# A change to a kernel

A Trainium2 kernel in raw Bass. Each change is traced through the code before it is run; then its result is given, and at the end why.

## The inputs

From the reference program:

~~~python
D_MODEL = 1024
BATCH = 1
SEQ = 1024
DEPTH = 1
DEC_BATCH = 8
DEC_SEQ = 4
PAST_LEN = 2048
PAGE_SIZE = 128
EPS = 1e-6
ROPE_THETA = 10000.0
N_MEM = 256
WINDOW = 128
A_HD = 64
A_HEADS = D_MODEL // 128
A_KV = A_HEADS // 4
A_GROUP = A_HEADS // A_KV
A_SCALE = A_HD ** -0.5
B_HEADS = D_MODEL // 256
B_DK = 128
B_DV = 128
CONV_W = 4
GDN_CHUNK = 64
B_CONV_CH = B_HEADS * (2 * B_DK + B_DV)
C_HEADS = 4
C_HD = 128
N_BRANCH = 3
BRANCH_W = A_HEADS * A_HD
D_FF = ((8 * D_MODEL + 3 * 256 - 1) // (3 * 256)) * 256
kernel_name = 'hybrid_swa_sink_gdn_memxattn_step'
_drawn_inputs = setup_inputs
def setup_inputs(seed: int = 0) -> dict:
    key = jax.random.key(seed)
    ks = jax.random.split(key, 26)
    f32 = jnp.float32
    def nrm(k, shape, scale):
        return jax.random.normal(k, shape, f32) * scale
    def gain(k, n):
        return 1.0 + 0.05 * jax.random.normal(k, (n,), f32)
    n_in = int(sum(_in_sizes()))
    dt = jnp.exp(jax.random.uniform(ks[13], (B_HEADS,), f32, math.log(1e-3), math.log(1e-1)))
    return {
        'x_prompt': nrm(ks[0], (BATCH, SEQ, D_MODEL), 1.0),
        'x_sample': nrm(ks[1], (DEC_BATCH, DEC_SEQ, D_MODEL), 1.0),
        'mem_prompt': nrm(ks[2], (BATCH, N_MEM, D_MODEL), 1.0),
        'state_win_k': nrm(ks[3], (DEC_BATCH, WINDOW, A_KV, A_HD), 1.0),
        'state_win_v': nrm(ks[4], (DEC_BATCH, WINDOW, A_KV, A_HD), 1.0),
        'state_conv': nrm(ks[5], (DEC_BATCH, CONV_W - 1, B_CONV_CH), 1.0),
        'state_rec': nrm(ks[6], (DEC_BATCH, B_HEADS, B_DK, B_DV), 0.5),
        'cache_mem_k': nrm(ks[7], (DEC_BATCH, N_MEM, C_HEADS, C_HD), 1.0),
        'cache_mem_v': nrm(ks[8], (DEC_BATCH, N_MEM, C_HEADS, C_HD), 1.0),
        'ln_mix_pre': gain(ks[9], D_MODEL),
        'w_in': nrm(ks[10], (D_MODEL, n_in), D_MODEL ** -0.5),
        'attn_sink': nrm(ks[11], (A_HEADS,), 0.5),
        'gdn_conv_w': nrm(ks[12], (CONV_W, B_CONV_CH), CONV_W ** -0.5),
        'gdn_a_log': jnp.log(jax.random.uniform(ks[14], (B_HEADS,), f32, 1.0, 16.0)),
        'gdn_dt_bias': dt + jnp.log(-jnp.expm1(-dt)),
        'gdn_norm_w': gain(ks[15], B_DV),
        'ln_mem': gain(ks[16], D_MODEL),
        'w_mem_kv': nrm(ks[17], (D_MODEL, 2 * C_HEADS * C_HD), D_MODEL ** -0.5),
        'w_branch': nrm(ks[18], (N_BRANCH, BRANCH_W, D_MODEL), BRANCH_W ** -0.5),
        'w_out': nrm(ks[19], (D_MODEL, D_MODEL), D_MODEL ** -0.5),
        'ln_mix_post': gain(ks[20], D_MODEL),
        'ln_ffn_pre': gain(ks[21], D_MODEL),
        'w_ffn_in': nrm(ks[22], (D_MODEL, 2 * D_FF), D_MODEL ** -0.5),
        'w_ffn_out': nrm(ks[23], (D_FF, D_MODEL), D_FF ** -0.5),
        'ln_ffn_post': gain(ks[24], D_MODEL),
    }
def setup_inputs(seed=0):
    import zlib
    import numpy as np
    out = dict(_drawn_inputs(seed))
    spreads = {}
    factors = {'attn_sink': 7.238}
    for name, (base, spread) in spreads.items():
        noise = np.random.default_rng([zlib.crc32(name.encode()), seed]).standard_normal(out[name].shape)
        drawn = base * np.exp(spread * noise) if base else spread * noise
        out[name] = jnp.asarray(drawn.astype(out[name].dtype))
    for name, factor in factors.items():
        out[name] = (out[name] * factor).astype(out[name].dtype)
    return out
~~~

## The kernel

This version passes the check below. Parts that the changes do not touch are left out, as marked.

~~~python
from contextlib import ExitStack
import numpy as np
import concourse.bass as bass
from concourse import mybir
F32 = mybir.dt.float32
F32R = mybir.dt.float32r
BF16 = mybir.dt.bfloat16
ALU = mybir.AluOpType
ACT = mybir.ActivationFunctionType
AX = mybir.AxisListType
P = 128
D = 1024
KT = D // P
SEQ, DB, DS = 1024, 8, 4
NS = DB * DS
N = SEQ + NS
CH = N // 3
MEM = 256
WIN = 128
AH, AKV, AHD = 8, 2, 64
BH = 4
# ... lines 22 to 32 left out
def constants():
# ... lines 34 to 48 left out
    half = AHD // 2
# ... lines 50 to 67 left out
def build(nc, io):
    ctx = ExitStack()
    def sb(name, shape, dt=F32, on=None):
        return (on or ctx).enter_context(nc.sbuf_tensor(name, shape, dt))
# ... lines 72 to 119 left out
    g_mm = sem("g_mm")
# ... lines 121 to 170 left out
    UC = units(NPB)
# ... lines 172 to 208 left out
    rw_mm, rw_cp, rw_st, rw_in, ks_ok, r_ok = (sem(n) for n in "rw_mm rw_cp rw_st rw_in ks_ok r_ok".split())
    e_tk, e_tv, e_kk, e_kq, e_ks, e_x0, e_y, e_xx, e_xt, e_u, e_o1, e_sp, e_o2, e_ot = (
        sem("e_" + n) for n in "tk tv kk kq ks x0 y xx xt u o1 sp o2 ot".split())
    kd_ok, vb_ok, dec_ok, dm_ok, kq_ok, at_st, al_ok = (sem(n) for n in "kd_ok vb_ok dec_ok dm_ok kq_ok at_st al_ok".split())
    c_x, c_xt, c_y, vn_ok, c_o1, c_o, c_s, c_ob = (
        sem(n) for n in "c_x c_xt c_y vn_ok c_o1 c_o c_s c_ob".split())
# ... lines 215 to 217 left out
    a_s, a_mx, a_nm, a_sk, a_e, a_t, a_pt, a_v, av_ok = (
        sem(n) for n in "a_s a_mx a_nm a_sk a_e a_t a_pt a_v av_ok".split())
# ... lines 220 to 235 left out
        return par[:, q, bass.ds(t, 1), :]
    cE = ExitStack()
    tlo = sb("tlo", [3 + NS, 12 * P], on=cE)
    wkT = sb("wkT", [P, DB, P], on=cE)
# ... lines 240 to 268 stand in the diff
    f_in = sem("f_in")
    f_pe, f_ac, f_dv = sem("f_pe"), sem("f_ac"), sem("f_dv")
    m_in = [sem("m_in0"), sem("m_in1")]
    m_kt, m_ka, m_kd, m_sc = sem("m_kt"), sem("m_ka"), sem("m_kd"), sem("m_sc")
    g_up, g_ad = sem("g_up"), sem("g_ad")
    f_st = sem("f_st")
    s_in = pad0
    LOAD_G = {0: 18, 1: 19, 2: 20, 5: 21, 9: 22, 10: 23}
    PE_E = ("out", "win_kt0", "bcast", "win_kt1", "x0", "new_sc", "mem_rows", "y", "win_rows", "xt", "mem_pt", "u_w",
            "win_pt", "w_q_s", "vn", "win_o", "o", "sumsq", "mem_o")
    AC_E = ("kv_out", "new_out", "tail_out", "wkT0", "dec", "rq", "wkT1", "mem_s", "x0", "win_s", "y", "mem_exp",
            "win_exp", "win_sk", "mem_p", "win_p", "vn", "sq", "root")
    DV_E = ("ug", "d0", "d1", "d2", "d3", "mr", "kb", "kd", "vb", "dcm", "at0", "at", "kq", "x_", "xt0", "at1", "eg",
            "el", "mem_mx", "mem_nm", "win_m0", "win_m1", "win_mx", "win_nx", "win_nm", "win_sk", "mem_rd", "mem_n",
            "xt", "win_dn", "win_rd", "win_n", "uT", "wT", "vT", "qe", "vm0", "win_c0", "win_c1", "win_o0", "win_o1",
            "o_", "s_e", "n0", "n1", "n2", "oq", "oz", "n3", "o_z", "vm1", "mem_o")
    PEn, ACn, DVn = (lambda s: PE_E.index(s) + 1), (lambda s: AC_E.index(s) + 1), (lambda s: DV_E.index(s) + 1)
# ... lines 286 to 289 left out
    UD = UC + 72
    UO = UD + 72
    UF = UO + 24
    ORDER = (0, 1, 2)
    aS.close()
    cD = ExitStack()
    actD = sb("actD", [P, 2, KT, N], F32R, on=cD)
    cB = ExitStack()
    brw = sb("brw", [P, 4, N], on=cB)
    cB.close()
    cR = ExitStack()
# ... lines 301 to 303 left out
    accT = sb("accT", [P, KT, N], on=cD)
    cG = ExitStack()
    gat = sb("gat", [P, 2, 2, N], on=cG)
    prd = sb("prd", [P, 2, CH], on=cG)
    cG.close()
# ... lines 309 to 312 left out
    cX = ExitStack()
    xs2 = sb("xs2", [P, 2, D], on=cX)
    cX.close()
    sg = sb("sg", [P, N], on=cD)
    fr = sb("fr", [P, N], on=cD)
    cD.close()
    xf = sb("xf", [P, NT + 1, D], on=cD)
    cD.close()
    s_x1 = dram("s_x1", [NT + 1, P, D])
    b_in = sem("b_in")
    b_hi, b_lo = sem("b_hi"), sem("b_lo")
# ... lines 324 to 326 left out
    q_mx = sem("q_mx")
    r_in = [sem("r_in0"), sem("r_in1")]
    t_tr, t_sq, t_ms, t_rt, t_rd, t_y, t_x1 = (sem("t_" + n) for n in "tr sq ms rt rd y x1".split())
    t_xst = [sem("t_xst0"), sem("t_xst1")]
    u_sq, u_ms, u_rt, u_rd, u_xs, u_tr, u_hi, u_lo = (sem("u_" + n) for n in "sq ms rt rd xs tr hi lo".split())
    f_sg, f_fr, f_hi, f_lo = sem("f_sg"), sem("f_fr"), sem("f_hi"), sem("f_lo")
    o_mm, o_ad = sem("o_mm"), sem("o_ad")
    wbv = io["w_branch"]
    wov = io["w_out"].rearrange("(k p) n -> p k n", p=P)
    wfv = io["w_ffn_in"].rearrange("(k p) n -> p k n", p=P)
    wgv = io["w_ffn_out"].rearrange("(f p) n -> f p n", p=P)
# ... lines 338 to 343 stand in the diff
        slot, turn = t % 4, 16 * (t // 4) + 16
        return (r_in + q_in)[slot], turn if slot < 2 else 96 + turn
    def add_row(eng, t, slot, rows):
        eng.wait_ge(t_y, 2 + t + 1)
# ... lines 348 to 356 left out
    def _(sp):
        sp.sem_inc(x_nm, 2)
        sp.sem_inc(y_st[0], 16)
        sp.sem_inc(y_st[1], 16)
# ... lines 361 to 400 left out
        sp.dma_start(s_kv.rearrange("a p n -> p a n")[:, :, 0:WIN], st[:, 0:2, :]).then_inc(p_in, 16)
# ... lines 402 to 430 left out
        def load_tile(t, b):
            def cols(src, w=P):
# ... lines 433 to 435 left out
            sp.dma_start(gin[:, b, 4:12, :], cols(s_qkv[4:12])).then_inc(l_in["kv"][b], 16)
            sp.dma_start(awin[:, b], cols(s_kv, 2 * WIN)).then_inc(l_in["win"][b], 16)
            sp.dma_start(mbf[:, b], io["k_swa"][bass.ds(t, 1)].rearrange("a q s -> (a q) s").bitcast(BF16)).then_inc(l_in["win"][b], 16)
            for v in range(2):
                rows = slice(64 * v, 64 * v + 64)
                sp.dma_start(qz[rows, b, 4 * v:4 * v + 4, :], cols(s_qa)[rows]).then_inc(l_in["qa"][b], 16)
            sp.dma_start(gin[:, b, 0:4, :], cols(s_qkv[0:4])).then_inc(l_in["q"][b], 16)
            sp.dma_start(ain[:, b], cols(s_qc)).then_inc(l_in["qc"][b], 16)
            sp.dma_start(gin[:, b, 12:16, :], cols(s_z)).then_inc(l_in["z"][b], 16)
# ... lines 445 to 470 left out
        sp.sem_inc(c_ob, 1)
# ... lines 472 to 485 left out
        def load_wb(j):
# ... lines 487 to 489 left out
            dst = slab(raw, n % 2)
            for h in range(2):
                if ORDER[j // 4] == 0:
                    sp.dma_start(dst[64 * h:64 * h + 64], src.rearrange("(v g d) n -> v d g n", v=2, g=4)[h]).then_inc(w_in[n % 2], 16)
# ... lines 494 to 500 stand in the diff
            m = 8 * ORDER[j // 4] + 2 * (j % 4)
            sp.dma_start(gat[:, j % 2], s_gate[m:m + 2].rearrange("n p t -> p n t")).then_inc(q_in[j % 2], 16)
        sp.wait_ge(c_ob, 2 + NT - 1)
        sp.wait_ge(ob_st, 16 + 16 * NT)
# ... lines 505 to 508 left out
        cols = lambda src, n: src.rearrange("n p t -> p n t")[:, :, n:]
        sp.dma_start(lkv[:], s_kv.rearrange("n p t -> p n t")[:, :, SEQ:SEQ + WIN]).then_inc(f_in, 16)
        sp.dma_start(ext[:, 0:2, :], cols(s_kv, WIN + SEQ)).then_inc(f_in, 16)
        sp.dma_start(dq[:, 0:12, :], cols(s_qkv, SEQ)).then_inc(f_in, 16)
        sp.dma_start(dq[:, 12:16, :], cols(s_z, SEQ)).then_inc(f_in, 16)
        sp.dma_start(da[:, 0:4, :], cols(s_qa, SEQ)).then_inc(f_in, 16)
        sp.dma_start(da[:, 4:8, :], cols(s_qc, SEQ)).then_inc(f_in, 16)
        def store_tail():
            sp.wait_ge(f_ac, ACn("tail_out"))
            sp.dma_start(io["conv_prompt"][0], tlo[0:3, :]).then_inc(f_st, 16)
            for b in range(DB):
                sp.dma_start(io["conv_sample"][b], tlo[4 + DS * b:7 + DS * b, :]).then_inc(f_st, 16)
        def store_new(v):
            dst, pdst = (("win_k_sample", "win_k_prompt"), ("win_v_sample", "win_v_prompt"))[v]
            sp.wait_ge(f_ac, ACn("new_out"))
            sp.dma_start(io[pdst][0].rearrange("s v d -> s (v d)"), kvo[:, 0, v, :]).then_inc(f_st, 16)
            for b in range(DB):
                sp.dma_start(io[dst][b, WIN - DS:WIN].rearrange("s v d -> s (v d)"), kvo[DS * b:DS * b + DS, 1, v, :]).then_inc(f_st, 16)
        for x in range(2 * DB):
            b, name = x % DB, "cache_mem_k" if x < DB else "cache_mem_v"
            sp.wait_ge(m_kt, 2 * x + 2)
            sp.dma_start(ck[:, x % 2], io[name][b].rearrange("(t s) h d -> s t (h d)", s=P)).then_inc(m_in[x % 2], 16)
# ... lines 531 to 533 left out
            if x == 3:
                sp.wait_ge(c_s, 1 + NT)
                sp.dma_start(io["rec_prompt"][0].rearrange("h k v -> k h v"), st[:]).then_inc(f_st, 16)
# ... lines 537 to 540 left out
            if x == 7:
                for b in range(DB):
                    sp.dma_start(sd[:, b], io["state_rec"][b].rearrange("h k v -> k h v")).then_inc(s_in, 16)
        def store_dec(f, name):
            sp.wait_ge(f_dv, DVn(name))
            sp.dma_start(cols(s_br[4 * f:4 * f + 4], SEQ), dob[:, f]).then_inc(f_st, 16)
        store_dec(0, "win_o1")
        load_wb(0)
        sp.wait_ge(f_st, 16 * (1 + 2 * (1 + DB) + 1 + DB + 1))
# ... lines 550 to 562 stand in the diff
        for j in range(12):
            if j + 2 < 12:
                load_wb(j + 2)
                load_q(j + 2)
            if j in (0, 4):
                load_br(j // 4 + 1)
        for m in range(8):
# ... lines 570 to 576 stand in the diff
            sp.wait_ge(w_lo, n + 1)
            for h in range(2):
                sp.dma_start(raw[:, slot, 4 * h:4 * h + 4, :], view[:, 4 * h:4 * h + 4, bass.ds(col, P)]).then_inc(w_in[slot], 16)
        def load_fo(n, slot, f):
# ... lines 581 to 590 left out
        for src, dst in (("state_win_k", "win_k_sample"), ("state_win_v", "win_v_sample")):
            sp.dma_start(io[dst][:, 0:WIN - DS].rearrange("b s v d -> b (s v d)"),
                         io[src][:, DS:WIN].rearrange("b s v d -> b (s v d)")).then_inc(o_st, 16)
        load_f(NPF, NPF % 2, wfv, 0)
        load_f(NPF + 1, (NPF + 1) % 2, wfv, FF)
        sp.sem_inc(t_xst[0], 16)
        sp.sem_inc(t_xst[1], 16)
# ... lines 598 to 616 left out
        sp.wait_ge(g_mm, 6 + UF + 6 * NF)
# ... lines 618 to 633 left out
    def _(pool):
        pool.sem_inc(w_lo, 2)
# ... lines 636 to 638 left out
        def split_at(n, slot, landed, done):
            pool.wait_ge(w_in[slot], landed)
            pool.wait_ge(g_mm, done)
# ... lines 642 to 644 left out
            pool.tensor_tensor(wsp[:, slot, 1], raw[:, slot], wsp[:, slot, 0].bitcast(F32),
                               ALU.subtract).then_inc(w_lo, 1)
        def split(n, slot, landed):
            split_at(n, slot, landed, 6 + units(n - 1))
# ... lines 649 to 659 left out
        pool.sem_inc(dm_ok, 1)
# ... lines 661 to 706 left out
    def _(pe):
        pe.sem_inc(g_mm, 6)
        pe.sem_inc(ss_mm, 1)
# ... lines 710 to 717 left out
        def gemm(n, slot, m=P, chunks=range(3)):
            pe.wait_ge(w_lo, n + 3)
            for c in chunks:
# ... lines 721 to 726 left out
                mm.then_inc(g_mm, 1)
# ... lines 728 to 757 left out
        for j in range(8):
# ... lines 759 to 765 left out
            mm.then_inc(g_mm, 1)
# ... lines 767 to 948 left out
        pe.sem_inc(m_kt, 4)
        pe.sem_inc(m_sc, 1)
# ... lines 951 to 968 left out
        pe.wait_ge(f_dv, DVn("d3"))
# ... lines 970 to 988 left out
        pe.wait_ge(f_dv, DVn("el"))
# ... lines 990 to 1015 left out
        def update(j):
            half, h = divmod(j, 4)
            pe.wait_ge(f_dv, DVn(f"vm{half}"))
            if j >= 3:
                pe.wait_ge(g_ad, j - 2)
            pe.matmul(psum[:, (3, 5, 4)[j % 3], :], dkd[:, h, :], vnm[:, h], start=True, stop=True).then_inc(g_up, 1)
# ... lines 1022 to 1027 left out
        pe.wait_ge(f_dv, DVn("xt0"))
# ... lines 1029 to 1048 left out
        pe.wait_ge(f_dv, DVn("at1"))
# ... lines 1050 to 1064 left out
        pe.wait_ge(f_dv, DVn("mem_n"))
# ... lines 1066 to 1068 left out
        pe.wait_ge(f_dv, DVn("xt"))
# ... lines 1070 to 1074 left out
        pe.wait_ge(f_dv, DVn("win_n"))
# ... lines 1076 to 1082 left out
        pe.wait_ge(f_dv, DVn("wT"))
# ... lines 1084 to 1094 left out
        pe.wait_ge(f_dv, DVn("vT"))
# ... lines 1096 to 1109 left out
        pe.wait_ge(f_dv, DVn("qe"))
# ... lines 1111 to 1117 left out
        mm = pe.matmul(psum[:, 7, 3 * P:4 * P], ones, dsq[:], start=True, stop=True)
        done(mm, "sumsq")
        pe.wait_ge(f_dv, DVn("win_o1"))
# ... lines 1121 to 1141 left out
        pe.sem_inc(o_mm, 48)
        passes = ((0, 0), (0, 1), (1, 0))
        for j in range(12):
            n, a4 = NPD + j, 4 * ((j // 4) % 2)
            pe.wait_ge(w_lo, n + 3)
            for half in range(2):
# ... lines 1148 to 1155 stand in the diff
                    mm.then_inc(g_mm, 1)
        def full_chunk(slot, c, bank=None):
            bank = c if bank is None else bank
            for k in range(KT):
                for q, (a, h) in enumerate(passes):
                    mm = pe.matmul(psum[:, bank, 0:CH], wsp[:, slot, a, k, :], actD[:, h, k, CH * c:CH * c + CH],
                                   start=(k == 0 and q == 0), stop=(k == KT - 1 and q == 2))
            mm.then_inc(g_mm, 1)
# ... lines 1164 to 1170 stand in the diff
            mm.then_inc(g_mm, 1)
        for m in range(8):
            n = NPO + m
# ... lines 1174 to 1180 stand in the diff
                mm = pe.transpose(psum[0:rows, 2 * slot + k // 4, P * (k % 4):P * (k % 4) + P], accT[:, k, col:col + rows], ident)
            mm.then_inc(t_tr, 1)
        def turn_back(t, slot, rows):
            pe.wait_ge(u_xs, 2 + t + 1)
# ... lines 1185 to 1200 left out
        def in_panel(n, slot, read, before, chunks=range(3)):
# ... lines 1202 to 1252 left out
    def _(act):
        act.sem_inc(g_ev, 3)
        act.sem_inc(y_a, 2)
# ... lines 1256 to 1262 left out
        def hi_x(n, slot, rows, dst, col):
            act.wait_ge(x_tr, n + 1)
            act.activation(dst[:, 0, :, bass.ds(col, rows)],
                           psum[:, 3 + 2 * slot:5 + 2 * slot, :].rearrange("p b (k t) -> p (b k) t", t=P)[:, :, 0:rows],
                           ACT.Copy).then_inc(x_hi, 1)
# ... lines 1268 to 1282 left out
        act.activation(scT[:].rearrange("p n c -> p (n c)"), psum[:, 7, 0:336], ACT.Copy).then_inc(sc_c, 1)
# ... lines 1284 to 1288 left out
        def evac_conv(n, slot):
# ... lines 1290 to 1292 left out
            for c in range(3):
                act.wait_ge(g_mm, 6 + 3 * n + c + 1)
                w = CH if c < 2 else SEQ - 2 * CH
                if c == 2:
                    act.activation(by_step(cv[:, slot, 3 + SEQ:])[:, :, 3:7], by_step(psum[:, 2, w:CH]), ACT.Copy)
                    act.activation(cv[:, slot, 3 + CH * c:3 + CH * c + w], psum[:, c, 0:w], ACT.Copy).then_inc(cv_in, 1)
                    act.activation(tail[:, bass.ds(n, 1), :].rearrange("p a t -> p (a t)"),
                                   psum[:, 2, w - 3:CH], ACT.Copy).then_inc(g_ev, 1)
                else:
                    act.activation(cv[:, slot, 3 + CH * c:3 + CH * c + w], psum[:, c, 0:w], ACT.Copy).then_inc(g_ev, 1)
# ... lines 1303 to 1322 left out
        def copy_row(n, dst_of, func, before=None):
            for c in range(3):
                act.wait_ge(g_mm, 6 + 3 * n + c + 1)
# ... lines 1326 to 1337 left out
        act.activation(ssq[0:NS, :, NT:NT + 1], ssps[0:NS, :, NT:NT + 1], ACT.Copy).then_inc(ssq_ok, 1)
        for n in range(B_A, B_VA):
            act.wait_ge(y_d, (3, 4)[n - B_A] if n < B_A + 2 else YD(n - 2))
            for c in range(3):
                act.wait_ge(g_mm, 6 + 3 * n + c + 1)
# ... lines 1343 to 1351 left out
        for c in range(3):
            act.wait_ge(g_mm, 6 + 3 * n + c + 1)
            act.activation(y2[0:8, 0, CH * c:CH * c + CH], psum[0:8, c, 0:CH], ACT.Copy).then_inc(g_ev, 1)
        act.wait_ge(y_d, YD(B_K))
        for j in range(8):
            act.wait_ge(g_mm, 6 + units(B_MEM + j) + 1)
            dst = mkT[:, j, :] if j < 4 else y[:, (j - 4) // 2, MEM * (j % 2):MEM * (j % 2) + MEM]
            act.activation(dst, psum[:, j % 3, 0:MEM], ACT.Copy).then_inc(g_ev, 1)
            if j == 0:
                act.wait_ge(mt, 1)
                act.activation(ba[:, 0:NT, :], psum[:, 5, 0:8 * NT].rearrange("p (t c) -> p t c", c=8), ACT.Copy)
                act.activation(ba[0:NS, NT, :], psum[0:NS, 5, 8 * NT:8 * NT + 8], ACT.Copy).then_inc(mc, 1)
# ... lines 1364 to 1373 left out
            if j == 6:
# ... lines 1375 to 1381 left out
                act.activation(gcm[:], psum[:, 5, 0:32].rearrange("p (t h) -> p t h", h=BH), ACT.Copy).then_inc(rw_cp, 1)
                act.wait_ge(pp, 11)
                act.activation(rr[:, 1], rr[:, 0], ACT.Sqrt).then_inc(pa, 1)
        for s in range(2):
            for v in range(2):
                j = 2 * s + v
                act.wait_ge(mt, 1 + j + 1)
                act.activation(mout[:, s, :] if v == 0 else mv[:, s, :], psum[:, 5 + j % 2, :], ACT.Copy).then_inc(mc, 1)
        act.wait_ge(rw_mm, 1)
        act.activation(rowt[:].rearrange("n x i -> n (x i)"), psum[0:BH * NT, 7, 0:2 * P], ACT.Copy).then_inc(rw_cp, 1)
        for c in range(3):
            act.sem_inc(gs_st[c], 16)
        act.sem_inc(a_st[0], 16)
        act.sem_inc(a_st[1], 16)
        act.sem_inc(a_pt, 1)
# ... lines 1397 to 1399 left out
        act.activation(idb[:], ident, ACT.Copy).then_inc(st0, 1)
        act.activation(snk[:, 1, :], snk[:, 0, :], ACT.Copy, scale=-1.0).then_inc(st0, 1)
        def act_tile(i, b):
            t = 2 * i + b
            def copy(waits, dst, src, done):
                act.wait_ge(*waits)
                act.activation(dst, src, ACT.Copy).then_inc(done, 1)
# ... lines 1407 to 1465 left out
        for x in range(2):
            act.dma_start(wkv[:, x], io[("state_win_k", "state_win_v")[x]].rearrange("b s v d -> s b (v d)")).then_inc(f_in, 16)
        act.dma_start(dmk[:], io["k_dmask"]).then_inc(f_in, 16)
        act.sem_inc(m_ka, 1)
# ... lines 1470 to 1474 left out
        def gates(*chunks):
            for x in chunks:
                c, u = x % 3, UC + 48 + x
                act.wait_ge(gs_st[c], 16 * (16 + x // 3) + 16)
                act.wait_ge(g_mm, 6 + u + 1)
                act.activation(gst[:, c], psum[:, c, 0:CH], ACT.Copy).then_inc(g_ev, 1)
                act.wait_ge(g_ev, 3 + u + 1)
                act.dma_start(s_gate[16 + x // 3][:, CH * c:CH * c + CH], gst[:, c]).then_inc(gs_st[c], 16)
# ... lines 1483 to 1495 left out
        for b in range(DB):
            act.wait_ge(m_kt, 4 + 2 * b + 1)
            act.wait_ge(m_sc, b + 1)
            act.activation(ckT[:, 0:2, :].rearrange("p h k -> p (h k)"), psum[:, 3, :], ACT.Copy).then_inc(m_ka, 1)
            if b in (0, 2, 3, 4, 6, 7):
                gates((5, 0, 6, 7, 8, 0, 9, 10)[b])
        act.wait_ge(m_sc, 1 + DB)
        fdone(act.activation(flat(mS[:]), psum[:, 5, 0:256], ACT.Copy), "mem_s")
        copy_e("x0", flat(dxx[:]), psum[0:Dn, 3, 0:P], "x0")
        gates(11)
        act.wait_ge(f_pe, PEn("new_sc"))
        for v in range(2):
            act.activation(sS[:, v, :], psum[:, (4, 7)[v], 0:P], ACT.Copy)
            mm = act.activation(sS[0:Dn, 2 + v, :], psum[0:Dn, (4, 7)[v], 256:256 + P], ACT.Copy)
        fdone(mm, "win_s")
        copy_e("y", flat(dyy[:]), psum[0:Dn, 3, P:2 * P], "y")
        act.wait_ge(f_dv, DVn("mem_nm"))
        fdone(act.activation(mR[:], psum[:, 6, 0:256], ACT.Exp, scale=P ** -0.5, bias=dsm[:, 1:2], accum_out=dsm[:, 2:3]), "mem_exp")
        gates(12)
        act.wait_ge(f_dv, DVn("win_nm"))
        for v in range(2):
            mm = act.activation(sR[:, v, :], sR[:, v, :], ACT.Exp, scale=AHD ** -0.5, bias=dsm[:, 6 + v:7 + v], accum_out=dsm[:, 8 + v:9 + v])
        fdone(mm, "win_exp")
        act.wait_ge(f_dv, DVn("win_sk"))
        fdone(act.activation(dsm[:, 12:14], dsm[:, 10:12], ACT.Exp), "win_sk")
        gates(13)
        copy_e("mem_p", flat(mS[:]), psum[:, 6, 0:256], "mem_pt")
        act.wait_ge(f_pe, PEn("win_pt"))
        act.activation(flat(sS[:, 0:2, :]), psum[:, 5, 0:256], ACT.Copy)
        fdone(act.activation(flat(sS[0:Dn, 2:4, :]), psum[0:Dn, 5, 256:512], ACT.Copy), "win_p")
        gates(14, 15, 16, 17)
        copy_e("vn", flat(dvn[:]), psum[0:Dn, 4, :], "vn")
        gates(18)
        act.wait_ge(f_dv, DVn("o_"))
        fdone(act.activation(dsq[:], dqe[:], ACT.Square), "sq")
# ... lines 1531 to 1558 stand in the diff
        def rows_psum(slot, rows):
            return psum[0:rows, 2 * slot:2 * slot + 2, :].rearrange("p b n -> p (b n)")
        def norm1(t, slot, rows):
            act.wait_ge(t_tr, t + 1)
            act.activation(jk[0:rows, slot, :], rows_psum(slot, rows), ACT.Square, accum_out=ns[0:rows, slot, 0, 0:1]).then_inc(t_sq, 1)
# ... lines 1564 to 1572 left out
        def hi_back(t, slot, rows, col):
            act.wait_ge(u_tr, t + 1)
            act.activation(actD[:, 0, :, bass.ds(col, rows)],
                           psum[:, 4:6, :].rearrange("p b (k t) -> p (b k) t", t=P)[:, :, 0:rows], ACT.Copy).then_inc(u_hi, 1)
# ... lines 1577 to 1585 left out
        act.wait_ge(b_in, 96)
# ... lines 1587 to 1593 left out
        def gt_panel(u, i, banks=(0, 1, 2)):
            for c, bank in enumerate(banks):
                act.wait_ge(g_mm, 6 + UF + u + c + 1)
# ... lines 1597 to 1599 left out
        act.sem_inc(f_hi, 3)
        def hi_f(i, fs):
            act.wait_ge(o_mm, 24 * i + 24)
            for c in range(3):
                act.wait_ge(f_fr, 3 + 3 * i + c + 1)
                act.activation(fT[:, fs, 0, CH * c:CH * c + CH], fr[:, CH * c:CH * c + CH], ACT.Copy).then_inc(f_hi, 1)
# ... lines 1606 to 1622 left out
    def _(dve):
        dve.sem_inc(x_lo, 2)
        dve.sem_inc(cv_st, 16)
# ... lines 1626 to 1634 left out
        def lo_x(n, slot, rows, dst, col):
            dve.wait_ge(x_hi, n + 1)
            src = psum[:, 3 + 2 * slot:5 + 2 * slot, :].rearrange("p b (k t) -> p (b k) t", t=P)[:, :, 0:rows]
            dve.tensor_tensor(dst[:, 1, :, bass.ds(col, rows)], src, dst[:, 0, :, bass.ds(col, rows)].bitcast(F32),
                              ALU.subtract).then_inc(x_lo, 1)
# ... lines 1640 to 1678 left out
        for n in range(B_A, B_VA):
# ... lines 1680 to 1682 left out
            dve.tensor_tensor(cv[:, n % 2, 0:N], cv[:, n % 2, 0:N], rope[:, 1, :], ALU.mult).then_inc(y_d, 1)
            dve.wait_ge(y_d, YD(n) - 1)
            dve.tensor_tensor(y2[:, n % 2, :], y2[:, n % 2, :], cv[:, n % 2, 0:N], ALU.add).then_inc(y_d, 1)
        dve.sem_inc(kq_ok, 1)
        dve.sem_inc(al_ok, 1)
        dve.sem_inc(c_o, 1)
        dve.sem_inc(c_s, 1)
        dve.sem_inc(av_ok, 1)
        dve.sem_inc(ob_st, 16)
# ... lines 1692 to 1728 left out
        def dve_tile(i, b):
# ... lines 1730 to 1733 left out
            for step in TILE:
# ... lines 1735 to 1744 left out
                elif step == "KK":
# ... lines 1746 to 1756 left out
                    dve.tensor_tensor(xt[:], bc_h(ident), xt[:], ALU.subtract).then_inc(at_st, 1)
# ... lines 1758 to 1760 left out
                elif step == "KS":
# ... lines 1762 to 1764 left out
                    dve.tensor_tensor(vb[:], vb[:], ks[:], ALU.subtract).then_inc(r_ok, 1)
# ... lines 1766 to 1799 left out
                elif step[0] == "X":
                    l = step[1]
                    if l < 6:
                        dve.wait_ge(e_xx, 5 * t + l)
                        dve.tensor_tensor(xx[:], xx[:], head4(5), ALU.subtract).then_inc(c_x, 1)
                    dve.wait_ge(e_xt, 6 * t + l)
                    dve.tensor_tensor(xt[:], xt[:], head4(7), ALU.subtract).then_inc(c_xt, 1)
                    if l < 5:
                        level(l + 2)
                elif step[0] == "S":
                    j = step[1]
                    cols = slice(2 * j, 2 * j + 2)
                    dve.wait_ge(a_s, 6 * t + j + 1)
                    dve.tensor_reduce(asm[:, S_MX, cols], psum[:, 3, :].rearrange("p (a k) -> p a k", a=2), AX.X, ALU.max).then_inc(a_mx, 1)
                    dve.wait_ge(a_mx, 6 * t + j + 1)
                    if j < 4:
                        dve.scalar_tensor_tensor(out=asm[:, S_NM, cols], in0=asm[:, S_MX, cols], scalar=-A_SC[j],
                                                 in1=snk[:, 1, cols], op0=ALU.mult, op1=ALU.min).then_inc(a_nm, 1)
                        dve.wait_ge(a_nm, 6 * t + j + 1)
                        dve.tensor_tensor(asm[:, S_SK, cols], asm[:, S_NM, cols], snk[:, 0, cols], ALU.add).then_inc(a_sk, 1)
                    else:
                        dve.tensor_scalar(asm[:, S_NM, cols], asm[:, S_MX, cols], -A_SC[j], None, ALU.mult).then_inc(a_nm, 1)
# ... lines 1822 to 1832 left out
                elif step[0] == "D":
                    f = step[1]
                    cols, heads, w = ((slice(0, 8), 8, AHD), (slice(8, 12), 4, P))[f]
                    if f == 0:
                        dve.wait_ge(a_es, t + 1)
                        dve.tensor_tensor(asm[:, S_DEN, cols], asm[:, S_SM, cols], asm[:, S_ES, cols], ALU.add).then_inc(a_dn, 1)
                    else:
                        dve.tensor_copy(asm[:, S_DEN, cols], asm[:, S_SM, cols]).then_inc(a_dn, 1)
                    dve.wait_ge(a_dn, 4 * t + 2 * f + 1)
                    dve.reciprocal(asm[:, S_RD, cols], asm[:, S_DEN, cols]).then_inc(a_dn, 1)
                    dve.wait_ge(a_dn, 4 * t + 2 * f + 2)
                    dve.wait_ge(av_ok, 6 * t + (5, 7)[f])
                    if f == 0:
                        o = oat[:, 0, :].rearrange("p (g v d) -> p g v d", g=4, v=2)
                        rd = asm[:, S_RD, cols].rearrange("p (v g) -> p g v", v=2).unsqueeze(3).to_broadcast([P, 4, 2, w])
                    else:
                        o = oat[:, 1, :].rearrange("p (h d) -> p h d", d=w)
                        rd = asm[:, S_RD, cols].unsqueeze(2).to_broadcast([P, heads, w])
                    dve.tensor_tensor(o, o, rd, ALU.mult).then_inc(a_on, 1)
        for i in range(4):
            for b in range(2):
# ... lines 1854 to 1859 stand in the diff
        own = lambda name: dve.wait_ge(f_dv, DVn(name))
        dP = lambda q: par[0:Dn, q, NT, :].unsqueeze(2).to_broadcast([Dn, BH, NS])
        dW = lambda q: par[0:Dn, q, NT, :].unsqueeze(2).to_broadcast([Dn, BH, P])
        bD = lambda ap: ap.unsqueeze(1).to_broadcast([Dn, BH, NS])
# ... lines 1864 to 1873 left out
        f("kd", dve.tensor_tensor(dkd[:], psum[0:Dn, 3, :].rearrange("p (h i) -> p h i", h=BH), dW(Q_KD), ALU.mult))
        f("vb", dve.tensor_tensor(dvb[:], psum[0:Dn, 4, :].rearrange("p (h i) -> p h i", h=BH), dW(Q_BETA), ALU.mult))
# ... lines 1876 to 1886 left out
        f("xt0", dve.tensor_tensor(dxt[:], idd, dxt[:], ALU.subtract))
# ... lines 1888 to 1944 left out
        for v in range(2):
            rows = slice(64 * v, 64 * v + 64)
            f(f"win_c{v}", dve.tensor_copy(dob[rows, 0], psum[rows, 3, P * v:P * v + P].rearrange("p (g t) -> p g t", g=4)))
        own("win_c1")
        for v in range(2):
            rows = slice(64 * v, 64 * v + 64)
            f(f"win_o{v}", dve.tensor_tensor(dob[rows, 0], dob[rows, 0], psum[rows, 3, 256 + P * v:256 + P * v + P].rearrange("p (g t) -> p g t", g=4), ALU.add))
        dve.wait_ge(f_pe, PEn("o"))
        f("o_", dve.tensor_tensor(dqe[:], dqe[:], q4(7, 2, P), ALU.add))
        el4 = del_[:].rearrange("p h (b s) -> p b h s", s=DS)[:, :, :, 0].unsqueeze(3)
        f("s_e", dve.tensor_tensor(sd[:], sd[:], el4.to_broadcast([P, DB, BH, P]), ALU.mult))
        dve.wait_ge(f_pe, PEn("sumsq"))
        f("n0", dve.tensor_tensor(duT[:], q4(7, 3, P), dnm[:], ALU.mult))
        own("n0")
        f("n1", dve.tensor_tensor(duT[:], duT[:], dnm[:], ALU.mult))
        own("n1")
        f("n2", dve.tensor_scalar(duT[:], duT[:], 1.0 / P, EPS, ALU.mult, ALU.add))
        f("oq", dve.tensor_tensor(dqe[:], dqe[:], dnm[:], ALU.mult))
        own("oq")
        f("oz", dve.tensor_tensor(dqe[:], dqe[:], dq[:, 12:16, :], ALU.mult))
        dve.wait_ge(f_ac, ACn("root"))
        f("n3", dve.reciprocal(dvT[:], dsq[:]))
        own("n3")
        f("o_z", dve.tensor_tensor(dob[:, 1], dqe[:], dvT[:], ALU.mult))
        for j in range(8):
            half, h = divmod(j, 4)
            dve.wait_ge(g_up, j + 1)
            own("s_e")
            dve.tensor_tensor(sd[:, 4 * half:4 * half + 4, h, :], sd[:, 4 * half:4 * half + 4, h, :],
# ... lines 1974 to 1982 stand in the diff
        dve.sem_inc(f_fr, 3)
        dve.sem_inc(f_lo, 3)
# ... lines 1985 to 2001 stand in the diff
                    cols = slice(CH * c, CH * c + CH)
                    dve.wait_ge(g_mm, 6 + UD + x + 1)
                    if r == 0:
                        dve.tensor_tensor(accT[:, m, cols], psum[:, c, 0:CH], gat[:, j % 2, half, cols], ALU.mult).then_inc(q_mx, 1)
                        dve.wait_ge(q_mx, 12 + x + 1)
                        dve.sem_inc(g_ev, 1)
                    else:
                        dve.wait_ge(q_mx, 12 + x - 1)
# ... lines 2010 to 2018 stand in the diff
        def apply1(t, slot, rows, gain):
            dve.wait_ge(t_rt, t + 1)
            dve.reciprocal(ns[0:rows, slot, 0, 3:4], ns[0:rows, slot, 0, 2:3]).then_inc(t_rd, 1)
            dve.wait_ge(t_rd, t + 1)
# ... lines 2023 to 2035 left out
        def lo_back(t, slot, rows, col):
            dve.wait_ge(u_hi, t + 1)
            src = psum[:, 4:6, :].rearrange("p b (k t) -> p (b k) t", t=P)[:, :, 0:rows]
            dve.tensor_tensor(actD[:, 1, :, bass.ds(col, rows)], src, actD[:, 0, :, bass.ds(col, rows)].bitcast(F32), ALU.subtract).then_inc(u_lo, 1)
# ... lines 2040 to 2050 left out
        dve.wait_ge(b_in, 96)
# ... lines 2052 to 2058 left out
        dve.memset(accT[:], 0.0).then_inc(o_ad, 1)
        def mul_f(i):
            for c in range(3):
                cols = slice(CH * c, CH * c + CH)
                dve.wait_ge(g_ev, 3 + UF + 3 * i + c + 1)
                dve.wait_ge(g_mm, 6 + UF + 6 * i + 3 + c + 1)
                dve.wait_ge(f_hi, 3 * i + c + 1)
                dve.wait_ge(f_lo, 3 * i + c + 1)
                dve.tensor_tensor(fr[:, cols], psum[:, c, 0:CH], sg[:, cols], ALU.mult).then_inc(f_fr, 1)
        def lo_f(i, fs):
            for c in range(3):
                cols = slice(CH * c, CH * c + CH)
                dve.wait_ge(f_hi, 3 + 3 * i + c + 1)
                dve.tensor_tensor(fT[:, fs, 1, cols], fr[:, cols], fT[:, fs, 0, cols].bitcast(F32), ALU.subtract).then_inc(f_lo, 1)
        def add_out(i, tiles):
            if tiles[0] == 0:
                dve.wait_ge(o_ad, 24 * i + 4)
            for m in tiles:
                for c in range(3):
                    x = 3 * m + c
                    cols = slice(CH * c, CH * c + CH)
                    dve.wait_ge(o_mm, 48 + 24 * i + x + 1)
                    dve.tensor_tensor(accT[:, m, cols], accT[:, m, cols], psum[:, 4 + x % 4, 0:CH], ALU.add).then_inc(o_ad, 1)
# ... lines 2082 to 2096 left out
        for c in range(3):
            for m in range(KT):
                x = KT * c + m
                cols = slice(CH * c, CH * c + CH)
# ... lines 2101 to 2103 left out
                dve.tensor_tensor(accT[:, m, cols], accT[:, m, cols], psum[:, 4 + x % 4, 0:CH], ALU.add).then_inc(o_ad, 1)
# ... lines 2105 to 2135 left out
~~~

## The check

Each version is built for the chip and then run in the instruction-level simulator with its race detector on. The run must end, and the outputs must be finite and agree with the reference within bounds. A version can fail by a data race, a semaphore race, a deadlock, NaN or inf, wrong values, a read of memory that it has not written, or a refusal by the build. The simulator fills memory that was never written with NaN and refuses most reads of bytes that still belong to an earlier tile.

## Change 1, to the kernel above

~~~diff
--- before.py
+++ after.py
@@ -240,29 +240,33 @@
     ckT = sb("ckT", [P, 4, MEM], on=cE)
     dkb = sb("dkb", [NS, BH, P], on=cE)
     lkv = sb("lkv", [P, 2, P], on=cE)
-    sd = sb("sd", [P, DB, BH, P], on=cE)
-    dob = sb("dob", [P, 3, 4, NS], on=cE)
-    kvo = sb("kvo", [P, 2, 2, P], on=cE)
+    ck = sb("ck", [P, 2, 2, 4 * P], on=cE)
+    wkv = sb("wkv", [P, 2, DB, P], on=cE)
+    vnm = sb("vnm", [NS, 4, 4, P], on=cE)
+    dkd, dvn = (sb(n, [NS, BH, P], on=cE) for n in "dkd dvn".split())
+    mS = sb("mS", [P, 2, P], on=cE)
+    duT, dvT, dqe, dsq, dnm = (sb(n, [P, BH, NS], on=cE) for n in "duT dvT dqe dsq dnm".split())
+    dsm = sb("dsm", [P, 20], on=cE)
+    dmk = sb("dmk", [P, WIN + NS], on=cE)
     ext = sb("ext", [P, 2, NS], on=cE)
-    dq = sb("dq", [P, 16, NS], on=cE)
-    da = sb("da", [P, 8, NS], on=cE)
-    wkv = sb("wkv", [P, 2, DB, P], on=cE)
-    dmk = sb("dmk", [P, WIN + NS], on=cE)
-    ck = sb("ck", [P, 2, 2, 4 * P], on=cE)
-    vnm = sb("vnm", [NS, 4, 4, P], on=cE)
     dia = sb("dia", [NS, 4, BH, NS], on=cE)
     dug, dmr, ddc, dat, dat1, dkq, dxt, dxx, dyy = (
         sb(n, [NS, BH, NS], on=cE) for n in "dug dmr ddc dat dat1 dkq dxt dxx dyy".split())
-    dkd, dvb, dvn = (sb(n, [NS, BH, P], on=cE) for n in "dkd dvb dvn".split())
+    dvb = sb("dvb", [NS, BH, P], on=cE)
     wq = sb("wq", [P, BH, DB, 2, DS], on=cE)
-    duT, dvT, dqe, dsq, dnm = (sb(n, [P, BH, NS], on=cE) for n in "duT dvT dqe dsq dnm".split())
+    sS = sb("sS", [P, 4, P], on=cE)
+    sR = sb("sR", [P, 2, WIN + NS], on=cE)
+    mR = sb("mR", [P, MEM], on=cE)
+    da = sb("da", [P, 8, NS], on=cE)
     deg = sb("deg", [P, BH, NS], on=cE)
     del_ = sb("del_", [P, BH, NS], on=cE)
-    mS = sb("mS", [P, 2, P], on=cE)
-    mR = sb("mR", [P, MEM], on=cE)
-    sS = sb("sS", [P, 4, P], on=cE)
-    sR = sb("sR", [P, 2, WIN + NS], on=cE)
-    dsm = sb("dsm", [P, 20], on=cE)
+    mid = ExitStack()
+    pad = sb("pad", [P, 216], on=mid)
+    sd = sb("sd", [P, DB, BH, P], on=mid)
+    dob = sb("dob", [P, 3, 4, NS], on=mid)
+    kvo = sb("kvo", [P, 2, 2, P], on=mid)
+    dq = sb("dq", [P, 16, NS], on=mid)
+    mid.close()
     cE.close()
     F_ST = 16 * (1 + 2 * (1 + DB) + 1 + DB + 3 + DB)
     F_IN = 16 * (9 + AH)
@@ -338,6 +342,9 @@
     y_view = io["y_prompt"].rearrange("b (t p) d -> (b t) p d", p=P)
     ys_view = io["y_sample"].rearrange("b s d -> (b s) d")
     BR_AT = {(j + k // 2, k % 2): (r, k) for r, j in ((1, 2), (2, 6)) for k in range(4)}
+    def BR_N(r, k):
+        return k if r == 0 else 12 + 4 * (r - 1) + k
+    MIX_N = lambda c, m: BR_N(3, 0) + (m if m < 4 else 4 + 4 * c + m - 4)
     def slab(t, slot):
         return t[:, slot].rearrange("p k n -> p (k n)").rearrange("p (k n) -> p k n", k=4)
     def x_landed(t):
@@ -494,7 +501,7 @@
                 else:
                     sp.dma_start(dst[:, 2 * h:2 * h + 2], src.rearrange("(k p) n -> p k n", p=P)[:, 2 * h:2 * h + 2]).then_inc(w_in[n % 2], 16)
         def load_br(r):
-            sp.wait_ge(b_lo, 4 * r + 1)
+            sp.wait_ge(b_lo, 1 + BR_N(r, 0))
             sp.dma_start(brw[:], s_br[4 * ORDER[r]:4 * ORDER[r] + 4].rearrange("n p t -> p n t")).then_inc(b_in, 16)
         def load_q(j):
             sp.wait_ge(q_mx, 6 * j + 6)
@@ -550,13 +557,14 @@
         sp.sem_inc(b_lo, 1)
         load_br(0)
         load_wb(1)
+        sp.wait_ge(f_dv, DVn("s_e"))
+        load_q(0)
+        load_q(1)
         store_dec(1, "o_z")
         sp.wait_ge(g_ad, 8)
         for b in range(DB):
             sp.dma_start(io["rec_sample"][b].rearrange("h k v -> k h v"), sd[:, b]).then_inc(f_st, 16)
         store_dec(2, "mem_o")
-        load_q(0)
-        load_q(1)
         sp.wait_ge(f_st, F_ST)
         for c in range(3):
             sp.wait_ge(gs_st[c], 16 + 16 * 24)
@@ -570,7 +578,7 @@
             n = NPO + m
             load_w(n, [(raw[:, n % 2, 4 * h:4 * h + 4, :], wov[:, 4 * h:4 * h + 4, P * m:P * m + P]) for h in range(2)])
         sp.wait_ge(q_mx, 12 + 72)
-        sp.wait_ge(b_hi, 20)
+        sp.wait_ge(b_hi, BR_N(3, 0))
         for j, name in enumerate(("ln_mix_post", "ln_ffn_pre", "ln_ffn_post")):
             sp.dma_start(gn[:, j, :], io[name].partition_broadcast(P)).then_inc(b_in, 16)
         def load_f(n, slot, view, col):
@@ -1148,8 +1156,10 @@
                 for c in range(3):
                     pe.wait_ge(g_ev, UD + 6 * j + 3 * half + c + 1)
                     for k in range(4):
-                        if j % 4 == 0 and half == 0 and c == 0:
-                            pe.wait_ge(b_lo, 1 + 4 * (j // 4) + k + 1)
+                        if j == 0 and half == 0:
+                            pe.wait_ge(b_lo, 1 + 4 * c + k + 1)
+                        elif j % 4 == 0 and half == 0 and c == 0:
+                            pe.wait_ge(b_lo, 1 + BR_N(j // 4, k) + 1)
                         for q, (a, h) in enumerate(passes):
                             mm = pe.matmul(psum[:, c, 0:CH], slab(wsp[:, :, a], n % 2)[:, k, P * half:P * half + P],
                                            actD[:, h, a4 + k, CH * c:CH * c + CH], start=(k == 0 and q == 0), stop=(k == 3 and q == 2))
@@ -1164,7 +1174,7 @@
         def mix_chunk(slot, c, first):
             for m in range(KT):
                 if first:
-                    pe.wait_ge(b_lo, 13 + m + 1)
+                    pe.wait_ge(b_lo, 1 + MIX_N(c, m) + 1)
                 for q, (a, h) in enumerate(passes):
                     mm = pe.matmul(psum[:, c, 0:CH], wsp[:, slot, a, m, :], actD[:, h, (m + 4) % 8, CH * c:CH * c + CH],
                                    start=(m == 0 and q == 0), stop=(m == KT - 1 and q == 2))
@@ -1174,7 +1184,7 @@
             pe.wait_ge(w_lo, n + 3)
             for c in range(3):
                 pe.wait_ge(g_ev, UO + 3 * m + c + 1)
-                mix_chunk(n % 2, c, m == 0 and c == 0)
+                mix_chunk(n % 2, c, m == 0)
         def turn_rows(t, slot, rows, col, ahead):
             pe.wait_ge(t_y, ahead)
             for k in range(KT):
@@ -1531,28 +1541,37 @@
         gates(19)
         act.wait_ge(f_dv, DVn("n2"))
         fdone(act.activation(dsq[:], duT[:], ACT.Sqrt), "root")
-        gates(*range(20, 24))
+        gates(20)
+        for c in range(3):
+            gates(21 + c)
+            act.wait_ge(b_in, 16)
+            act.wait_ge(g_mm, 6 + UD - 2 + c)
+            cols = slice(CH * c, CH * c + CH)
+            for k in range(4):
+                act.activation(actD[:, 0, k, cols], brw[:, k, cols], ACT.Copy).then_inc(b_hi, 1)
         def hi_br(r, k):
             act.wait_ge(b_in, 16 * r + 16)
             if k == 0:
                 act.wait_ge(g_mm, 6 + UD + (24 if r == 2 else 0))
             act.activation(actD[:, 0, 4 * (r % 2) + k, :], brw[:, k], ACT.Copy).then_inc(b_hi, 1)
-        for k in range(4):
-            hi_br(0, k)
         for j in range(12):
             for half in range(2):
                 if (j, half) in BR_AT:
                     hi_br(*BR_AT[j, half])
             act.wait_ge(q_in[j % 2], 16 * (j // 2) + 16)
             act.activation(gat[:, j % 2], gat[:, j % 2], ACT.Sigmoid).then_inc(q_sg, 1)
-        for m in range(8):
+        for m in range(4):
             act.wait_ge(q_mx, 12 + 48 + 3 * m + 3)
-            if m == 4:
-                act.wait_ge(g_mm, 6 + UO)
-            act.activation(actD[:, 0, (m + 4) % 8, :], accT[:, m, :], ACT.Copy).then_inc(b_hi, 1)
+            act.activation(actD[:, 0, m + 4, :], accT[:, m, :], ACT.Copy).then_inc(b_hi, 1)
+        for c in range(3):
+            cols = slice(CH * c, CH * c + CH)
+            act.wait_ge(g_mm, 6 + UO - 3 + c + 1)
+            for m in range(4, 8):
+                act.wait_ge(q_mx, 12 + 48 + 3 * m + c + 1)
+                act.activation(actD[:, 0, m - 4, cols], accT[:, m, cols], ACT.Copy).then_inc(b_hi, 1)
         for m in range(8):
             if m == 0:
-                act.wait_ge(b_lo, 21)
+                act.wait_ge(b_lo, 1 + MIX_N(2, 7) + 1)
             for c in range(3):
                 act.wait_ge(g_mm, 6 + UO + 3 * m + c + 1)
                 act.activation(accT[:, m, CH * c:CH * c + CH], psum[:, c, 0:CH], ACT.Copy).then_inc(g_ev, 1)
@@ -1854,6 +1873,7 @@
                 dve_tile(i, b)
         Dn = NS
         dve.sem_inc(m_kd, 1)
+        dve.sem_inc(q_mx, 12)
         dve.wait_ge(f_in, F_IN)
         def f(name, op):
             op.then_inc(f_dv, 1)
@@ -1974,9 +1994,16 @@
                               psum[:, (3, 5, 4)[j % 3], :].rearrange("p (b d) -> p b d", b=4), ALU.add).then_inc(g_ad, 1)
             if j == 3:
                 f("vm1", keep(1))
+        def lo_first(c):
+            cols = slice(CH * c, CH * c + CH)
+            for k in range(4):
+                dve.wait_ge(b_hi, 4 * c + k + 1)
+                dve.tensor_tensor(actD[:, 1, k, cols], brw[:, k, cols], actD[:, 0, k, cols].bitcast(F32), ALU.subtract).then_inc(b_lo, 1)
+        lo_first(0)
+        lo_first(1)
         dve.wait_ge(f_pe, PEn("mem_o"))
         f("mem_o", dve.tensor_copy(dob[:, 2], q4(6, 2, P)))
-        dve.sem_inc(q_mx, 12)
+        lo_first(2)
         dve.sem_inc(t_y, 2)
         dve.sem_inc(u_xs, 2)
         dve.sem_inc(u_lo, 2)
@@ -1985,17 +2012,23 @@
         dve.sem_inc(o_ad, 3)
         def lo_br(r, k):
             a = 4 * (r % 2) + k
-            dve.wait_ge(b_hi, 4 * r + k + 1)
+            dve.wait_ge(b_hi, BR_N(r, k) + 1)
             dve.tensor_tensor(actD[:, 1, a, :], brw[:, k], actD[:, 0, a, :].bitcast(F32), ALU.subtract).then_inc(b_lo, 1)
-        for k in range(4):
-            lo_br(0, k)
-        dve.wait_ge(f_st, F_ST)
+        def lo_mix(m, c=None):
+            cols = slice(0, N) if c is None else slice(CH * c, CH * c + CH)
+            dve.wait_ge(b_hi, MIX_N(c, m) + 1)
+            dve.tensor_tensor(actD[:, 1, (m + 4) % 8, cols], accT[:, m, cols], actD[:, 0, (m + 4) % 8, cols].bitcast(F32),
+                              ALU.subtract).then_inc(b_lo, 1)
         for j in range(12):
             r = j // 4
             dve.wait_ge(q_sg, j + 1)
+            if j == 4:
+                dve.wait_ge(f_st, F_ST)
             for half in range(2):
                 if (j, half) in BR_AT:
                     lo_br(*BR_AT[j, half])
+                if j >= 10:
+                    lo_mix(2 * (j - 10) + half)
                 for c in range(3):
                     x = 6 * j + 3 * half + c
                     m = 2 * (j % 4) + half
@@ -2010,9 +2043,9 @@
                         dve.tensor_tensor(prd[:, x % 2], psum[:, c, 0:CH], gat[:, j % 2, half, cols], ALU.mult).then_inc(g_ev, 1)
                         dve.wait_ge(g_ev, 3 + UD + x + 1)
                         dve.tensor_tensor(accT[:, m, cols], accT[:, m, cols], prd[:, x % 2], ALU.add).then_inc(q_mx, 1)
-        for m in range(8):
-            dve.wait_ge(b_hi, 12 + m + 1)
-            dve.tensor_tensor(actD[:, 1, (m + 4) % 8, :], accT[:, m, :], actD[:, 0, (m + 4) % 8, :].bitcast(F32), ALU.subtract).then_inc(b_lo, 1)
+                    if m == 7 and r == 2:
+                        for mm_ in range(4, 8):
+                            lo_mix(mm_, c)
         def mean1(t, slot, rows):
             dve.wait_ge(t_sq, t + 1)
             dve.tensor_scalar(ns[0:rows, slot, 0, 1:2], ns[0:rows, slot, 0, 0:1], 1.0 / D, EPS, ALU.mult, ALU.add).then_inc(t_ms, 1)
~~~

### Trace

1. Inventory of the diff.
 - Layout: `sd`, `dob`, `kvo`, `dq` move behind `pad` on a new stack `mid`; the other `cE` tensors are reordered.
 - New indices `BR_N` and `MIX_N`.
 - SP: `load_br` threshold; `load_q(0)` and `load_q(1)` now follow `s_e`; `gn` wait is `b_hi >= 20`.
 - PE: new `b_lo` waits for branch 0 and for the mix, per column chunk.
 - ACT: first hi copies per chunk after gates 21, 22, 23; mix hi copies for m 4..7 per chunk.
 - DVE: `q_mx` seed moves earlier; `lo_first`, `lo_mix`; the `F_ST` wait moves to j == 4; the mix lo work moves into the j loop.

2. Layout in bytes per partition from the `cE` base. `tlo` 6144, `wkT` 4096, `ckT` 4096, `dkb` 2048, `lkv` 1024 end at 17408. `ck`, `wkv`, `vnm` end at 41984; `dkd`, `dvn` at 46080; `mS` at 47104; five `du*` tensors at 49664; `dsm`, `dmk`, `ext` at 50656. From `dia` to `del_` it runs to 66784. `pad` takes 864, so `sd` starts at 67648 and `dq` ends at 89664. The growth is 880 bytes. The total of all stacks cannot be formed, since most allocations are left out.

3. Which later tensors cover these? `actD` is 67584 bytes, `brw` 16896, `accT` 33792, `gat` 16896, `prd` 2816. The old code loads `brw` while `vnm`, `mS`, `sd` and `duT` are live, so `brw` should lie in the dead first 17408 bytes. `accT` must be disjoint from `brw`, which is reloaded while it accumulates. That puts `accT` near 16896..50688, `gat` near 50688..67584, and `prd` from about 67584, over `sd`. The base offsets are in lines left out, so this is an inference, but `ext` ending at 50656 and `sd` starting at 67648 fit it.

4. Is anything in `dia`..`del_` live after `s_e`, when SP overwrites it with `gat`? DVE issues `s_e` after `f_pe >= PEn("o")`, later in PE order than `mem_pt`, `u_w`, `win_pt`, `w_q_s` and `win_o`. The Trainium skill states that matmuls complete in program order. So readers of `mR`, `sS`, `wq`, `dvb` and the small matrices are done. `del_` is read by `s_e` itself, whose completion raises `f_dv`. Later operands `duT`, `dvT`, `dqe`, `dnm`, `dsq`, `dkd`, `vnm`, `mS`, `ck` lie below 50656, and `dq`, `sd`, `dob` above. `keep(1)` runs afterwards; its body is left out, and nothing printed shows it reading the `gat` range.

5. Early `load_q`: it waits `q_mx >= 6` and `>= 12`, met by `dve.sem_inc(q_mx, 12)`. It reads `s_gate` rows 0..3. ACT's `gates(0)`, `gates(1)` and `gates(2)` wait `gs_st[c] >= 16*16+16`, so rows 0..15 have landed, and `s_e` follows ACT's `vn`, which follows those gates. Ordered.

6. `accT` is first written at x = 0, now without the `F_ST` wait. Sources of the outstanding stores are `sd` and `dob`, beyond `gat`; the `tlo` and `kvo` stores ended before `load_br(0)`. PE's readers of `ck`, `mS`, `vnm` are done by `f_pe mem_o`. `prd` is first written at r = 1, j = 4, and `if j == 4: dve.wait_ge(f_st, F_ST)` precedes it. The removed wait is covered there.

7. First hi chunks. For c = 0, `gates(21)` waits g_mm 6+UD-3+1, and the new wait is 6+UD-2, the same value. c = 1 needs UD-1 and c = 2 needs UD. Each marks one column chunk of the last gate panel done, and the copy writes only those columns. Whether the gate activations lie under `actD` with the same layout is in lines left out; a tensor of that shape would also put `cE` exactly 67584 above, which agrees with step 3.

8. Counts. `b_hi` for branch 0: 12; r = 1 gives 13..16; r = 2 gives 17..20; mix gives 21..36. `b_lo` has seed 1 and ends at 37. PE at j = 0, c = 2, k = 3 waits 1+8+3+1 = 13, exactly the end of `lo_first(2)`. j = 4, k = 0 waits 14; j = 8 waits 18. `load_br(1)` waits 13, `load_br(2)` waits 17: the prior branch has been read. ACT before overwriting `accT` waits 1+35+1 = 37, the final value.

9. Can DVE's `g_ev` increment for x = 0 overtake ACT's for gate 23? DVE reaches x = 0 only after `lo_first(2)`, which needs `b_hi` 12, given after `gates(23)` and its own `wait_ge(g_ev, 3 + u + 1)`. No mixing of increments.

10. Deadlock around `mem_o`: DVE waits for `b_hi` 8 before copying it. ACT needs gates 21, 22 and `b_in` 16 from `load_br(0)`, issued before SP's new waits. ACT does not wait for `mem_o`. SP's `store_dec(2)` waits for it but later. PE's interleaving is in lines left out; no printed PE wait names DVE's `mem_o`.

11. Mix, slots 4..7. DVE at j = 10, half 0 calls `lo_mix(0)` and needs `b_hi` 21. ACT gives it after the sigmoid of j = 11, which needs `load_q(11)`, waiting `q_mx >= 72`, that is 12+60 with j = 9 finished. Already true. `load_wb(11)` needs only panel j = 9 split, which PE has consumed. ACT m = 3 waits 12+48+12 = 72, also true. No cycle. PE then reads slots 0..3 (`a4` = 0), so slots 4..7 are free.

12. Mix, slots 0..3: ACT waits g_mm 6+UO-3+c+1, the last branch matmul on chunk c, and `q_mx` 60+3m+c+1; for m = 7, c = 2 that is 84, raised by x = 71 just before `lo_mix(4..7, 2)`. DVE waits 25..28, 29..32, 33..36, in ACT's order. PE's mix waits run 22..25 for m 0..3, then 26..29, 30..33, 34..37. Every chunk is guarded since `first` is now true for all c.

13. `gn` load: `b_hi >= 20` no longer covers mix reads, which touch `accT` and `actD`, both live later and so disjoint from `gn`. Had `gn` lain over `brw`, `gat` or `prd`, `q_mx >= 84` would close it, as DVE's last reads and the ACT work before them precede it.

14. Forecast: no fault is found on printed lines. The riskiest access is the `gat` load at `s_e` over decode scratch, closed by `sp.wait_ge(f_dv, DVn("s_e"))` with DVE's earlier wait for PE's `o`. Residual doubt lies in the omitted bases, `keep` and PE's gate interleaving. The version should pass.

Verdict before the run: it passes the check (chance of passing: 77 in 100).

### Result

The version passed the check. It also gave the right result on a Trainium2 chip.

## Why change 1 passed

A near version failed with a data race:

~~~text
RaceCondition: Single-core race (core 0)
WRITE(gat) without proper synchronization with prior op WRITE(sd) which is DVE instruction #778, but this WRITE is only synchronized with DVE instructions through #777. The current op is SDMA packets on HWDGE queue of SP (qSPDynamicHW) engines 0,1,2,3,4,5,6,7,8,9,10,11,12,13,14,15 (#374 on engine 0).
Prior Instruction I-13447 : DVE TensorTensor wait:S[f_dv]>=43 out=[dt.float32@sd_set+128:[[4096, 128], [512, 4], [1, 128]]] in=[dt.float32@sd_set+128:[[4096, 128], [512, 4], [1, 128]], dt.float32@psum_set+2560:[[4096, 128], [1, 512]]] op=AluOpType.add  update:S[g_ad]++1
[cut]
~~~

From that version to this one:

~~~diff
--- before.py
+++ after.py
@@ -244,4 +244,10 @@
     wkv = sb("wkv", [P, 2, DB, P], on=cE)
     vnm = sb("vnm", [NS, 4, 4, P], on=cE)
+    dkd, dvn = (sb(n, [NS, BH, P], on=cE) for n in "dkd dvn".split())
+    mS = sb("mS", [P, 2, P], on=cE)
+    duT, dvT, dqe, dsq, dnm = (sb(n, [P, BH, NS], on=cE) for n in "duT dvT dqe dsq dnm".split())
+    dsm = sb("dsm", [P, 20], on=cE)
+    dmk = sb("dmk", [P, WIN + NS], on=cE)
+    ext = sb("ext", [P, 2, NS], on=cE)
     dia = sb("dia", [NS, 4, BH, NS], on=cE)
     dug, dmr, ddc, dat, dat1, dkq, dxt, dxx, dyy = (
@@ -251,20 +257,14 @@
     sS = sb("sS", [P, 4, P], on=cE)
     sR = sb("sR", [P, 2, WIN + NS], on=cE)
-    dmk = sb("dmk", [P, WIN + NS], on=cE)
     mR = sb("mR", [P, MEM], on=cE)
-    ext = sb("ext", [P, 2, NS], on=cE)
     da = sb("da", [P, 8, NS], on=cE)
     deg = sb("deg", [P, BH, NS], on=cE)
     del_ = sb("del_", [P, BH, NS], on=cE)
     mid = ExitStack()
-    pad = sb("pad", [P, 800], on=mid)
+    pad = sb("pad", [P, 216], on=mid)
     sd = sb("sd", [P, DB, BH, P], on=mid)
     dob = sb("dob", [P, 3, 4, NS], on=mid)
     kvo = sb("kvo", [P, 2, 2, P], on=mid)
     dq = sb("dq", [P, 16, NS], on=mid)
-    dkd, dvn = (sb(n, [NS, BH, P], on=mid) for n in "dkd dvn".split())
-    duT, dvT, dqe, dsq, dnm = (sb(n, [P, BH, NS], on=mid) for n in "duT dvT dqe dsq dnm".split())
-    mS = sb("mS", [P, 2, P], on=mid)
-    dsm = sb("dsm", [P, 20], on=mid)
     mid.close()
     cE.close()
@@ -2023,4 +2023,6 @@
             r = j // 4
             dve.wait_ge(q_sg, j + 1)
+            if j == 4:
+                dve.wait_ge(f_st, F_ST)
             for half in range(2):
                 if (j, half) in BR_AT:
@@ -2045,5 +2047,4 @@
                         for mm_ in range(4, 8):
                             lo_mix(mm_, c)
-        dve.wait_ge(f_st, F_ST)
         def mean1(t, slot, rows):
             dve.wait_ge(t_sq, t + 1)
~~~

The risk is the early load of `gat`. SP now issues `load_q(0)` and `load_q(1)` after `sp.wait_ge(f_dv, DVn("s_e"))`, which is f_dv 43, while seven of the eight `g_ad` updates may still write `sd`. That wait covers `s_e` and earlier DVE work, not those updates. Placement covers them: with `pad = sb("pad", [P, 216], on=mid)` and the moved tensors, `sd` starts 67648 bytes above the `cE` base. On the inferred layout `gat` spans 50688 to 67584. The small operands needed after `s_e` end at 49664, apart from `dob` and `dq`, which stand above `sd`.

In the near version `dkd`, `dvn`, `mS`, the `du*` group and `dsm` stood above `sd`. Even with `pad` of 800, `sd` started at 62208, so 5376 bytes lay under `gat`, all in slot 1. The message names `WRITE(gat)` against `WRITE(sd)`. Its `sd_set+128` and `psum_set+2560` (bank 5) identify update j = 1, and its wait is f_dv 43. The DMA is likely `load_q(1)`. The message puts the end of SP's ordering before that update, and `sp.wait_ge(g_ad, 8)`, which would cover all eight updates, comes after the load. The rule comes from the message: a DMA write must be ordered after an engine's write to the same bytes.

On the inferred layout `prd` still overlaps `sd`; `if j == 4: dve.wait_ge(f_st, F_ST)` precedes its first write. The near version's later wait opens no second race there on the printed lines: from j = 2 on, DVE's `q_sg` wait follows `load_q(2)`, which SP issues after its own `sp.wait_ge(f_st, F_ST)`.

The trace in hindsight. The forecast was right. Steps 2 to 4 decided it: 67648 and 50656 recount, and `gat` is placed between them. Step 14's closure by the `s_e` wait is incomplete alone; the `sd` updates need step 4's placement. Steps 3 and 7 inferred bases from left-out allocations; the near message supports the overlap. Step 4 left `keep` open, step 5 relied on unprinted calls to `gates(0)` to `gates(2)`, and step 10 on PE's interleaving; the pass finds no fault in any of these on the run made. Step 6 correctly found that the moved `F_ST` wait precedes the first write of `prd`; it did not note that SP's `F_ST` wait before `load_q(2)` already orders that write.

To carry over. When a DMA load into reused SBUF is issued earlier, add up the byte ranges and list every reader and writer still running after the wait. Tensors whose use neither that wait nor any other ordering before the load covers must lie outside the loaded range.
